# A change to a kernel

A Trainium2 kernel in Tile for eight cores. Each change is traced through the code before it is run; then its result is given, and at the end why.

## The reference

~~~python
import jax, jax.numpy as jnp
from jax import lax
import numpy as np
D_MODEL = 1024
BATCH = 1
SEQ = 256
DEPTH = 2
MLSTM_HEADS = 4
MLSTM_HEAD_DIM = D_MODEL // MLSTM_HEADS
MLSTM_WIDTH = MLSTM_HEADS * MLSTM_HEAD_DIM
MLSTM_CHUNK = 64
QK_CONV_WIDTH = 4
CONV_WIDTH = D_MODEL
SHORT_CONV_K = 3
D_FF = 3584
N_EXPERTS = 8
TOP_K = 2
N_DENSE = (DEPTH + 1) // 2
N_MOE = DEPTH // 2
ALPHA = (2 * DEPTH) ** 0.25
BETA = (8 * DEPTH) ** -0.25
LN_EPS = 1e-5
SPLIT_SIZES = (2 * MLSTM_WIDTH, MLSTM_WIDTH, MLSTM_WIDTH, MLSTM_HEADS, MLSTM_HEADS,
               CONV_WIDTH, CONV_WIDTH, CONV_WIDTH, D_MODEL, D_MODEL)
PROJ_WIDTH = sum(SPLIT_SIZES)
kernel_name = 'hybrid_mlstm_shortconv_moe_deepnorm'
def _split_points():
    pts, acc = [], 0
    for s in SPLIT_SIZES[:-1]:
        acc += s
        pts.append(acc)
    return pts
def layer_norm(x, g, b):
    xf = x.astype(jnp.float32)
    mu = xf.mean(-1, keepdims=True)
    var = jnp.square(xf - mu).mean(-1, keepdims=True)
    y = (xf - mu) * lax.rsqrt(var + LN_EPS) * g.astype(jnp.float32) + b.astype(jnp.float32)
    return y.astype(x.dtype)
def causal_depthwise_conv(u, w):
    K = w.shape[0]
    return lax.conv_general_dilated(
        u, w[:, None, :].astype(u.dtype), window_strides=(1,), padding=[(K - 1, 0)],
        dimension_numbers=('NWC', 'WIO', 'NWC'), feature_group_count=u.shape[-1])
def mlstm_chunkwise(q, k, v, i_pre, f_pre):
    Bsz, H, S, d = q.shape
    L = MLSTM_CHUNK
    nc = S // L
    f32 = jnp.float32
    lf = jax.nn.log_sigmoid(f_pre.astype(f32))
    li = i_pre.astype(f32)
    def chunks(t):
        t = t.astype(f32).reshape((Bsz, H, nc, L) + t.shape[3:])
        return jnp.moveaxis(t, 2, 0)
    qc, kc, vc, lic = chunks(q), chunks(k), chunks(v), chunks(li)
    bc = jnp.cumsum(chunks(lf), axis=-1)
    mask = jnp.tril(jnp.ones((L, L), dtype=bool))
    def step(carry, xs):
        C, n, m = carry
        qj, kj, vj, bj, lij = xs
        a = bj + m[..., None]
        Dm = bj[..., :, None] - bj[..., None, :] + lij[..., None, :]
        Dm = jnp.where(mask, Dm, -jnp.inf)
        mt = jnp.maximum(a, Dm.max(-1))
        W = jnp.exp(Dm - mt[..., None])
        scores = jnp.einsum('bhtk,bhsk->bhts', qj, kj) * W
        inter = jnp.exp(a - mt)
        num = jnp.einsum('bhts,bhsv->bhtv', scores, vj) \
            + inter[..., None] * jnp.einsum('bhtk,bhkv->bhtv', qj, C)
        den = scores.sum(-1) + inter * jnp.einsum('bhtk,bhk->bht', qj, n)
        h = num / jnp.maximum(jnp.abs(den), jnp.exp(-mt))[..., None]
        bL = bj[..., -1]
        g = bL[..., None] - bj + lij
        m_new = jnp.maximum(bL + m, g.max(-1))
        decay = jnp.exp(bL + m - m_new)
        ws = jnp.exp(g - m_new[..., None])
        kw = kj * ws[..., None]
        C_new = decay[..., None, None] * C + jnp.einsum('bhsk,bhsv->bhkv', kw, vj)
        n_new = decay[..., None] * n + kw.sum(-2)
        return (C_new, n_new, m_new), h
    init = (jnp.zeros((Bsz, H, d, d), f32), jnp.zeros((Bsz, H, d), f32), jnp.zeros((Bsz, H), f32))
    _, hs = lax.scan(step, init, (qc, kc, vc, bc, lic))
    return jnp.moveaxis(hs, 0, 2).reshape(Bsz, H, S, d)
def token_mixer(h, w_in, b_gates, conv_qk, hn_gain, conv_short, w_out):
    Bsz, S, _ = h.shape
    H, Dh, W = MLSTM_HEADS, MLSTM_HEAD_DIM, MLSTM_WIDTH
    p = h @ w_in
    qk, v, o, ig, fg, cb, cc, cx, ga, gb = jnp.split(p, _split_points(), axis=-1)
    qk = jax.nn.silu(causal_depthwise_conv(qk, conv_qk))
    q, k = jnp.split(qk, 2, axis=-1)
    heads = lambda t: t.reshape(Bsz, S, H, Dh).transpose(0, 2, 1, 3)
    i_pre = (ig + b_gates[:H]).transpose(0, 2, 1)
    f_pre = (fg + b_gates[H:]).transpose(0, 2, 1)
    hm = mlstm_chunkwise(heads(q), heads(k) * (Dh ** -0.5), heads(v), i_pre, f_pre)
    hm = hm.transpose(0, 2, 1, 3)
    mu = hm.mean(-1, keepdims=True)
    var = jnp.square(hm - mu).mean(-1, keepdims=True)
    hm = (hm - mu) * lax.rsqrt(var + LN_EPS) * hn_gain.reshape(H, Dh).astype(jnp.float32)
    y_a = jax.nn.sigmoid(o) * hm.reshape(Bsz, S, W).astype(h.dtype)
    y_b = cb * causal_depthwise_conv(cc * cx, conv_short)
    merged = jax.nn.sigmoid(ga) * y_a + jax.nn.sigmoid(gb) * y_b
    return merged @ w_out
def swiglu(h, w13, w2):
    a, b = jnp.split(h @ w13, 2, axis=-1)
    return (jax.nn.silu(a) * b) @ w2
def moe_ffn(h, w_router, w13, w2):
    Bsz, S, D = h.shape
    t = h.reshape(Bsz * S, D)
    logits = (t @ w_router).astype(jnp.float32)
    top_v, top_i = lax.top_k(logits, TOP_K)
    probs = jax.nn.softmax(top_v, axis=-1)
    gates = (jax.nn.one_hot(top_i, N_EXPERTS, dtype=jnp.float32) * probs[..., None]).sum(-2)
    out = jnp.zeros_like(t)
    for e in range(N_EXPERTS):
        out = out + gates[:, e, None].astype(t.dtype) * swiglu(t, w13[e], w2[e])
    return out.reshape(Bsz, S, D)
def setup_float32(seed: int = 0) -> dict:
    key = jax.random.key(0)
    ks = jax.random.split(key, 20)
    f32 = jnp.float32
    nrm = lambda k, shape, scale: jax.random.normal(k, shape, f32) * scale
    D, H, W, Wc = D_MODEL, MLSTM_HEADS, MLSTM_WIDTH, CONV_WIDTH
    b_gates = jnp.concatenate(
        [nrm(ks[5], (DEPTH, H), 0.1),
         jnp.linspace(3.0, 6.0, H, dtype=f32)[None, :] + nrm(ks[6], (DEPTH, H), 0.1)], axis=-1)
    return {
        'x': nrm(ks[0], (BATCH, SEQ, D), 1.0),
        'c': nrm(ks[1], (BATCH, D), 1.0),
        'w_ada': nrm(ks[2], (DEPTH, D, 6 * D), 0.5 * D ** -0.5),
        'b_ada': nrm(ks[3], (DEPTH, 6 * D), 0.02),
        'w_in': nrm(ks[4], (DEPTH, D, PROJ_WIDTH), D ** -0.5),
        'b_gates': b_gates,
        'conv_qk': nrm(ks[7], (DEPTH, QK_CONV_WIDTH, 2 * W), QK_CONV_WIDTH ** -0.5),
        'hn_gain': 1.0 + nrm(ks[8], (DEPTH, W), 0.05),
        'conv_short': nrm(ks[9], (DEPTH, SHORT_CONV_K, Wc), SHORT_CONV_K ** -0.5),
        'w_out': nrm(ks[10], (DEPTH, D, D), BETA * D ** -0.5),
        'ln_g': 1.0 + nrm(ks[11], (DEPTH, 2, D), 0.05),
        'ln_b': nrm(ks[12], (DEPTH, 2, D), 0.02),
        'dense_w13': nrm(ks[13], (N_DENSE, D, 2 * D_FF), D ** -0.5),
        'dense_w2': nrm(ks[14], (N_DENSE, D_FF, D), BETA * D_FF ** -0.5),
        'w_router': nrm(ks[15], (N_MOE, D, N_EXPERTS), D ** -0.5),
        'moe_w13': nrm(ks[16], (N_MOE, N_EXPERTS, D, 2 * D_FF), D ** -0.5),
        'moe_w2': nrm(ks[17], (N_MOE, N_EXPERTS, D_FF, D), BETA * D_FF ** -0.5),
    }
def reference_float32(x, c, w_ada, b_ada, w_in, b_gates, conv_qk, hn_gain, conv_short, w_out,
              ln_g, ln_b, dense_w13, dense_w2, w_router, moe_w13, moe_w2):
    cond = jax.nn.silu(c)
    for l in range(DEPTH):
        mod = (cond @ w_ada[l] + b_ada[l])[:, None, :]
        sh_a, sc_a, g_a, sh_f, sc_f, g_f = jnp.split(mod, 6, axis=-1)
        h = x * (1 + sc_a) + sh_a
        y = token_mixer(h, w_in[l], b_gates[l], conv_qk[l], hn_gain[l], conv_short[l], w_out[l])
        x = layer_norm(ALPHA * x + (1 + g_a) * y, ln_g[l, 0], ln_b[l, 0])
        h = x * (1 + sc_f) + sh_f
        if l % 2 == 0:
            y = swiglu(h, dense_w13[l // 2], dense_w2[l // 2])
        else:
            y = moe_ffn(h, w_router[l // 2], moe_w13[l // 2], moe_w2[l // 2])
        x = layer_norm(ALPHA * x + (1 + g_f) * y, ln_g[l, 1], ln_b[l, 1])
    return x
_drawn_inputs = setup_float32
def setup_float32(seed=0):
    import zlib
    import numpy as np
    out = dict(_drawn_inputs(seed))
    spreads = {}
    factors = {'hn_gain': 3.098}
    for name, (base, spread) in spreads.items():
        noise = np.random.default_rng([zlib.crc32(name.encode()), seed]).standard_normal(out[name].shape)
        drawn = base * np.exp(spread * noise) if base else spread * noise
        out[name] = __import__('jax').numpy.asarray(drawn.astype(out[name].dtype))
    for name, factor in factors.items():
        out[name] = (out[name] * factor).astype(out[name].dtype)
    return out
def setup_inputs():
    return {k: jnp.asarray(v).astype(jnp.bfloat16) for k, v in setup_float32(0).items()}
def reference(**inputs):
    out = reference_float32(**{k: v.astype(jnp.float32) for k, v in inputs.items()})
    return jax.tree.map(lambda v: v.astype(jnp.bfloat16), out)
~~~

## The kernel

This version passes the check below. Parts that the changes do not touch are left out, as marked.

~~~python
import numpy as np
import ml_dtypes
from concourse import mybir
import concourse.bass as bass
AF = mybir.ActivationFunctionType
ALU = mybir.AluOpType
BF = mybir.dt.bfloat16
F32 = mybir.dt.float32
I32 = mybir.dt.int32
G8 = [list(range(8))]
ALPHA = 4.0 ** 0.25
EPS = 1e-5
ALL = ("core_a", "core_b", "hbm")
SYNC = mybir.DependencyInfo(mybir.DependencyClass.Sync, mybir.DependencyReason.DATA)
def input_shard_spec():
    return {
        "hn_gain": (None, ALL),
        "conv_short": (None, None, ALL),
        "w_out": (None, ALL, None),
        "dense_w2": (None, ALL, None),
        "moe_w13": (None, "hbm", None, None),
        "moe_w2": (None, "hbm", ("core_a", "core_b"), None),
    }
def kernel(tc, ins, outs):
    nc = tc.nc
    V, S, T, P, Y = nc.vector, nc.scalar, nc.tensor, nc.gpsimd, nc.sync
# ... lines 27 to 33 left out
    io = np.tile(np.arange(1, 257, dtype=np.float32), (128, 1))
    cst_d = nc.inline_tensor(np.concatenate([eye, tri, io], 1).astype(ml_dtypes.bfloat16), name="cst_tab")
    with tc.sbuf_pool(name="wp", bufs=8) as wp, tc.sbuf_pool(name="cp", bufs=1) as cp, \
            tc.sbuf_pool(name="ap", bufs=1) as ap, \
            tc.psum_pool(name="ps", bufs=4) as ps, tc.psum_pool(name="pb", bufs=4) as pb:
        def W(shape):
            return wp.tile(shape, BF, tag="W", name="wt")
        def PS(shape, dt=F32):
            return ps.tile(shape, dt, tag="ps", name="pst")
        def PB(shape, dt=F32):
            return pb.tile(shape, dt, tag="pb", name="pbt")
        def ld(o, i, after=None):
            d = tc.keep_in_program_order(Y.dma_start(o, i))
            for ev in (after if isinstance(after, tuple) else (after,)):
                if ev is not None:
                    tc.add_manual_dep(d.ins, ev.ins.name, SYNC, reason="pace loads")
            return d
        bc = lambda c: c.unsqueeze(2).to_broadcast([128, 8, 32])
        tb = lambda c: c.unsqueeze(1).to_broadcast([128, 8, 32])
        kt = lambda t: t.rearrange("p (k t) -> p k t", k=8)
        rowsA = cp.tile([16, 128], BF, name="rowsA")
        cst = cp.tile([128, 512], BF, name="cst")
# ... lines 56 to 58 left out
        keep = tc.keep_in_program_order
        def act(*a, **k):
            return keep(S.activation(*a, **k))
        def acopy(o, i):
            return keep(S.copy(o, i))
        def preload(n):
            return keep(S.preload_act_table_set(n))
        preload("silu_and_others")
        rows = cp.tile([128, 128], BF, name="rows")
        wz = ap.tile([128, 256], BF, tag="qk3", name="wz")
        V.memset(wz[:], 0.0)
        def warm(n, rhs, w):
            po = PS([128, 256])
            for _ in range(n):
                T.matmul(po[:], w, rhs, start=True, stop=True)
        warm(20, wz[:], wz[:, 0:128])
        adaA = [None, None]
        adaB = [None, None]
        def load_ada(l, part, after=None):
            v = ins["w_ada"][l].rearrange("(k p) f -> p k f", p=128)
            if part == 0:
                adaA[l] = W([128, 8, 256])
                return ld(adaA[l][:], v[:, :, bass.ds(pid * 256, 256)], after)
            adaB[l] = W([128, 8, 512])
            return ld(adaB[l][:], v[:, :, bass.ds(pid * 512 + 2048, 512)], after)
        load_ada(0, 0)
        ld(rowsA[8:10, :], ins["b_ada"][0, bass.ds(pid * 256, 256)].rearrange("(m p) -> m p", p=128))
        xtok = ap.tile([128, 2, 1024], BF, tag="he0", name="xtok")
        ld(xtok[:], ins["x"][0].rearrange("(a p) d -> p a d", p=128))
        xown = ap.tile([32, 1024], BF, tag="yt2", name="xown")
        ld(xown[:], ins["x"][0, bass.ds(pid * 32, 32), :])
        bgs = cp.tile([128, 16], BF, name="bgs")
        ld(bgs[:], ins["b_gates"].rearrange("l g -> (l g)").partition_broadcast(128))
        cqk = cp.tile([8, 2, 256], BF, name="cqk")
        P.dma_start(cqk[:], ins["conv_qk"].rearrange("l t (j x) -> (l t) j x", j=2)[:, :, bass.ds(hd * 256, 256)])
        P.dma_start(rows[74:80, :], ins["conv_short"].rearrange("l j c -> (l j) c"))
        P.dma_start(rows[80:82, :], ins["hn_gain"][:, :])
        P.dma_start(rows[66:70, :], ins["b_ada"][0, bass.ds(pid * 512 + 2048, 512)].rearrange("(m p) -> m p", p=128))
        P.dma_start(rows[64:66, :], ins["b_ada"][1, bass.ds(pid * 256, 256)].rearrange("(m p) -> m p", p=128))
        P.dma_start(rows[70:74, :], ins["b_ada"][1, bass.ds(pid * 512 + 2048, 512)].rearrange("(m p) -> m p", p=128))
        Y.dma_start(rows[0:32, :], ins["ln_g"].rearrange("l j (k p) -> (l j k) p", p=128))
        Y.dma_start(rows[32:64, :], ins["ln_b"].rearrange("l j (k p) -> (l j k) p", p=128))
        ones = cp.tile([128, 128], BF, name="ones")
        P.memset(ones[:], 1.0)
        onesD = cp.tile([128, 128], BF, name="onesD")
        P.memset(onesD[:], 1.0 / 1024)
        onesH = cp.tile([128, 128], BF, name="onesH")
        P.memset(onesH[:], 1.0 / 256)
        onef = cp.tile([128, 256], F32, name="onef")
        P.memset(onef[:], 1.0)
        epst = cp.tile([128, 1], F32, name="epst")
        P.memset(epst[:], EPS)
        lnet = cp.tile([128, 1], F32, name="lnet")
        P.memset(lnet[:], float(np.log(EPS)))
        mixw = [{}, {}]
        def mix_g(l):
            w = mixw[l]
            w["g"] = cp.tile([128, 8, 8], BF, name="wg%d" % l)
            with nc.allow_non_contiguous_dma(reason="gate columns"):
                return ld(w["g"][:], ins["w_in"][l].rearrange("(k p) f -> p k f", p=128)[:, :, 4096:4104])
        def mix_qkv(l, s, after=None):
            w = mixw[l]
            if "qk" not in w:
                w["qk"] = W([128, 8, 768])
            ld(w["qk"][:, :, 256 * s:256 * s + 256],
               ins["w_in"][l].rearrange("(k p) f -> p k f", p=128)[:, :, bass.ds(hd * 256 + 1024 * s, 256)], after)
        def mix_r(l, s, after=None):
            w = mixw[l]
            if "r" not in w:
                w["r"] = W([128, 8, 768])
            off = (5128, 6152, 4104, 3072, 7176, 8200)[s]
            ld(w["r"][:, :, 128 * s:128 * s + 128],
               ins["w_in"][l].rearrange("(k p) f -> p k f", p=128)[:, :, bass.ds(pid * 128 + off, 128)], after)
        def mix_o(l):
            mixw[l]["o"] = ap.tile([128, 1024], BF, tag="yt3", name="wo")
            ld(mixw[l]["o"][:], ins["w_out"][l])
        dw = {}
        def load_d13(h, after=None):
            if h == 0:
                dw["13"] = W([128, 8, 896])
            w13v = ins["dense_w13"][0].rearrange("(k p) f -> p k f", p=128)
            for b in range(2):
                ld(dw["13"][:, 4 * h:4 * h + 4, 448 * b:448 * b + 448], w13v[:, 4 * h:4 * h + 4, bass.ds(pid * 448 + 3584 * b, 448)], after if b == 0 else None)
        def load_d2(h, after=None):
            if h == 0:
                dw["2"] = W([112, 4, 1024])
            ld(dw["2"][:, 2 * h:2 * h + 2], ins["dense_w2"][0].rearrange("(k p) f -> p k f", p=112)[:, 2 * h:2 * h + 2], after)
        m13 = ins["moe_w13"][0].rearrange("e (k p) f -> e p k f", p=128)
        m2 = ins["moe_w2"][0].rearrange("e (k p) f -> e p k f", p=128)
        mw = {}
        def load_moe(i, h, after=None):
            e, j = divmod(i, 3)
            if h == 0:
                mw[e, j] = W([128, 8, 896] if j < 2 else [128, 7, 1024])
            t = mw[e, j]
            if j < 2:
                ld(t[:, 4 * h:4 * h + 4, :], m13[e, :, 4 * h:4 * h + 4, bass.ds(qt * 896 + 3584 * j, 896)], after)
            elif h == 0:
                ld(t[:, 0:4, :], m2[e, :, 0:4], after)
            else:
                ld(t[:, 4:7, :], m2[e, :, 4:7], after)
        ptA = PS([128, 16], BF)
        T.transpose(ptA[:, 0:10], rowsA[0:10, :], ident[0:10, 0:10])
        cond = cp.tile([128, 8], BF, name="cond")
        act(cond[:], ptA[:, 0:8], AF.Silu)
        bA0 = cp.tile([128, 2], F32, name="bA0")
        V.tensor_copy(bA0[:], ptA[:, 8:10])
        preload("natural_log_exp_and_others")
        def allgather(o, i):
            with tc.collective(replica_groups=G8, shared_outs=[o], sems=1) as cc:
                inc = cc.remote_dma_broadcast_einops(o, i, remote_sem=cc.sems[0], repeat="R p f -> S p R f")
                cc.wait_inc(cc.sems[0], inc, acquire=[o])
        def gemv(w, n, bias, mo):
            pm = PS([128, 8])
            for m in range(n):
                for k in range(8):
                    T.matmul(pm[:, m:m + 1], w[:, k, 128 * m:128 * m + 128], cond[:, k:k + 1], start=(k == 0), stop=(k == 7))
            return V.tensor_add(mo, pm[:, 0:n], bias)
        moA0 = cp.tile([128, 2], F32, name="moA0")
        ev = gemv(adaA[0], 2, bA0[:], moA0[:])
        mgA0 = cp.tile([128, 8, 2], F32, name="mgA0")
# ... lines 180 to 206 left out
        def plus1(l, s):
            t = cp.tile([128, 8], F32, name="os%d%d" % (l, s))
            V.tensor_scalar_add(t[:], secs[l, s], 1.0)
            return t
        pq = PS([128, 2, 16], BF)
        for m in range(2):
            for j in range(2):
                T.transpose(pq[:, m, 8 * j:8 * j + 8], cqk[:, j, 128 * m:128 * m + 128], ident[0:8, 0:8])
        warm(24, wz[:], wz[:, 0:128])
        cqT = cp.tile([128, 2, 16], F32, name="cqT")
        keep(V.tensor_copy(cqT[:], pq[:]))
        bg = cp.tile([128, 4], F32, name="bg")
        keep(V.tensor_copy(bg[:], bgs[:].rearrange("p (g h) -> p g h", h=4)[:, :, bass.ds(hd, 1)].rearrange("p g h -> p (g h)")))
        wgo = [None, None]
        dgs = [None, None]
        def prep_gate(l):
            wgo[l] = cp.tile([128, 8, 2], BF, name="wgo%d" % l)
            keep(V.tensor_copy(wgo[l][:], mixw[l]["g"][:].rearrange("p k (j h) -> p k j h", h=4)[:, :, :, bass.ds(hd, 1)].rearrange("p k j h -> p k (j h)")))
        def prep_conv(l, g):
            if g == 0:
                dgs[l] = ap.tile([128, 19, 128], BF, tag="he1", name="dg")
            for m in range(2):
                for j in range(4):
                    c = 8 * g + 4 * l + j
                    keep(V.tensor_scalar_mul(dgs[l][:, m * 8 + 4 * g + j, :], ident, cqT[:, m, c:c + 1]))
        def prep_short(l):
            for j in range(3):
                keep(V.tensor_scalar_mul(dgs[l][:, 16 + j, :], ident, csh[:, 3 * l + j:3 * l + j + 1]))
        prep_conv(0, 0)
        prep_gate(0)
        os_ = {(0, 1): plus1(0, 1)}
        h0 = ap.tile([128, 8, 256], BF, tag="hc", name="h0")
        for k in range(8):
            xp = xps[k // 4][:, k % 4, :]
            if k % 8 in (0, 1, 3, 4, 6):
                V.tensor_scalar(h0[:, k, :], xp, os_[0, 1][:, k:k + 1], secs[0, 0][:, k:k + 1], ALU.mult, ALU.add)
            else:
                act(h0[:, k, :], xp, AF.Identity, bias=secs[0, 0][:, k:k + 1], scale=os_[0, 1][:, k:k + 1])
        pt = PS([128, 128], BF)
        T.transpose(pt[:, 0:82], rows[0:82, :], ident[0:82, 0:82])
        prm = cp.tile([128, 82], F32, name="prm")
        keep(V.tensor_copy(prm[:], pt[:, 0:82]))
        csh = cp.tile([128, 6], F32, name="csh")
        keep(V.tensor_scalar_mul(csh[:], prm[:, 74:80], 0.5))
        hng = cp.tile([128, 2], F32, name="hng")
        keep(V.tensor_scalar_mul(hng[:], prm[:, 80:82], 0.25))
        prep_conv(0, 1)
        prep_short(0)
        ax = [cp.tile([128, 256], BF, name="axh"), cp.tile([128, 256], BF, name="axl")]
        def split_residual(f):
            P.tensor_copy(ax[0][:], f)
            P.tensor_sub(ax[1][:], f, ax[0][:])
        xo = PS([128, 8, 32], BF)
        for k in range(8):
            T.transpose(xo[:, k, :], xown[:, 128 * k:128 * k + 128], ident[0:32, 0:32])
        xrf = cp.tile([128, 256], F32, name="xrf")
        V.tensor_scalar_mul(xrf[:], xo[:].rearrange("p k t -> p (k t)"), ALPHA)
        split_residual(xrf[:])
        def mixer(l, hr, hs, mid=None):
            w = mixw[l]
            wqk, wr, dg = w["qk"], w["r"], dgs[l]
            gps = []
            for j in range(2):
                g = PS([128, 256])
                for k in range(8):
                    T.matmul(g[:], wgo[l][:, k, 1 - j:2 - j].to_broadcast([128, 128]), hr(k), start=(k == 0), stop=(k == 7))
                gs = ap.tile([128, 256], F32, tag="gs%d" % j, name="gs")
                act(gs[:], g[:], AF.Identity, bias=bg[:, 2 * l + 1 - j:2 * l + 2 - j])
                gps.append(gs)
            fg, ig = gps
            def proj(wt, c0, m):
                pj = (PS if m % 2 else PB)([128, 256])
                for k in range(8):
                    T.matmul(pj[:], wt[:, k, c0 + 128 * m:c0 + 128 * m + 128], hr(k), start=(k == 0), stop=(k == 7))
                return pj
            na = ap.tile([128, 256], F32, tag="g0", name="na")
            V.scalar_tensor_tensor(na[:], fg[:], -1.0, fg[:], ALU.mult, ALU.min)
            act(na[:], na[:], AF.Exp)
            act(na[:], na[:], AF.Ln, bias=1.0)
            lf = ap.tile([128, 256], F32, tag="g1", name="lf")
            V.scalar_tensor_tensor(lf[:], fg[:], 0.0, na[:], ALU.min, ALU.subtract)
            Bc = ap.tile([128, 256], F32, tag="g2", name="Bc")
            V.tensor_tensor_scan(Bc[:], onef[:], lf[:], 0.0, ALU.mult, ALU.add)
            rr = ap.tile([128, 256], F32, tag="g3", name="rr")
            V.tensor_sub(rr[:], ig[:], Bc[:])
            Mc = ap.tile([128, 256], F32, tag="g4", name="Mc")
            V.tensor_tensor_scan(Mc[:], rr[:], rr[:], 0.0, ALU.max, ALU.max)
            rcol = ap.tile([128, 2], F32, tag="g5", name="rcol")
            junk = ap.tile([128, 128], F32, tag="th0", name="junk")
            for a in range(2):
                V.tensor_tensor_reduce(junk[:], rr[:, 128 * a:128 * a + 128], ident, 1.0, 0.0, ALU.mult, ALU.add, rcol[:, a:a + 1])
            us = []
            for t in range(4):
                pj = proj(wqk, 0, t)
                u = ap.tile([128, 259], BF, tag="u%d" % t, name="u")
                V.memset(u[:, 0:3], 0.0)
                V.tensor_copy(u[:, 3:259], pj[:])
                us.append(u)
            wm = []
            for a in range(2):
                n = 256 - 128 * a
                t = ap.tile([128, n], F32, tag="wm%d" % a, name="wm")
# ... lines 309 to 312 left out
            em = ap.tile([128, 256], F32, tag="g7", name="em")
# ... lines 314 to 318 left out
            for t in range(4):
# ... lines 320 to 322 left out
                s = ap.tile([128, 256], BF, tag="qk%d" % t, name="qk")
# ... lines 324 to 326 left out
            for a in range(2):
# ... lines 328 to 330 left out
                vs = ap.tile([128, 1], F32, tag="vs%d" % a, name="vs")
                vt = ap.tile([128, 256], F32, tag="vt%d" % a, name="vt")
                act(vt[:], pv[:], AF.Copy, accum_out=vs[:])
                V.tensor_scalar_mul(vs[:], vs[:], 1.0 / 256)
                v = ap.tile([128, 256], BF, tag="vc%d" % a, name="vc")
# ... lines 336 to 338 left out
            for a in range(2):
# ... lines 340 to 343 left out
                p = ap.tile([128, n], BF, tag="pT%d" % a, name="pT")
# ... lines 345 to 347 left out
            for s in range(3):
                po = proj(wr, 0, 3 + s)
                t = ap.tile([128, 256], BF, tag="th%d" % s, name="th")
# ... lines 351 to 355 left out
            gg = ap.tile([128, 256], BF, tag="gg", name="gg")
# ... lines 357 to 359 left out
            den = PS([128, 256])
            T.matmul(den[:], ones[:], pT[0][:], start=True, stop=False)
            T.matmul(den[:, 128:256], ones[:], pT[1][:], start=False, stop=True)
            nm = PB([128, 2, 256])
            for m, c0 in enumerate((eg * 128, (1 - eg) * 128)):
                T.matmul(nm[:, m, :], vc[0][:, bass.ds(c0, 128)], pT[0][:], start=True, stop=False)
                T.matmul(nm[:, m, 128:256], vc[1][:, bass.ds(c0, 128)], pT[1][:], start=False, stop=True)
            den2 = ap.tile([128, 256], F32, tag="den2", name="den2")
            act(den2[:], den[:], AF.Square)
            sq = ap.tile([128, 2, 256], BF, tag="sq", name="sq")
            act(sq[:], nm[:], AF.Square)
            dnb = ap.tile([128, 256], BF, tag="dnb", name="dnb")
            V.scalar_tensor_tensor(dnb[:], den2[:], EPS, em[:], ALU.mult, ALU.max)
            ya = ap.tile([128, 256], F32, tag="ya", name="ya")
            V.scalar_tensor_tensor(ya[:], nm[:, 0, :], hng[:, l:l + 1], gg[:], ALU.mult, ALU.mult)
            pcc = proj(wr, 0, 0)
            ms = PS([128, 256])
            T.matmul(ms[:], ident, dnb[:], start=True, stop=False)
            for m in range(2):
                T.matmul(ms[:], onesH[:], sq[:, m, :], start=False, stop=(m == 1))
            ccs = ap.tile([128, 256], BF, tag="ccs", name="ccs")
            acopy(ccs[:], pcc[:])
            rs = ap.tile([128, 256], F32, tag="rs", name="rs")
            act(rs[:], ms[:], AF.Ln)
            act(rs[:], rs[:], AF.Exp, scale=-0.5)
            pcx = proj(wr, 0, 1)
            uu = ap.tile([128, 258], BF, tag="uu", name="uu")
            V.memset(uu[:, 0:2], 0.0)
            V.tensor_mul(uu[:, 2:258], pcx[:], ccs[:])
            V.tensor_mul(ya[:], ya[:], rs[:])
            pcb = proj(wr, 0, 2)
            cbs = ap.tile([128, 256], BF, tag="cbs", name="cbs")
# ... lines 392 to 395 left out
            yb = ap.tile([128, 256], BF, tag="yb", name="yb")
            V.tensor_mul(yb[:], pu[:], cbs[:])
            mg = ap.tile([128, 256], BF, tag="mg", name="mg")
            V.tensor_add(mg[:], ya[:], yb[:])
            return mg
        def exchange(part, scale):
            yss, rvs = [], []
            pz = PB([128, 256])
            T.matmul(pz[:], ident, ax[0][:], start=True, stop=False)
            last = None
            for hf in range(2):
                ys = ap.tile([128, 8, 4, 32], BF, tag="ys%d" % hf, name="ys")
# ... lines 408 to 415 left out
                        last_s = act(dst, src, AF.Copy, scale=scale[:, d:d + 1])
                yss.append(ys)
                rvs.append(ap.tile([128, 8, 128], BF, tag="rv%d" % hf, name="rv"))
            warm(8, yss[0][:, 0:2].rearrange("p j k t -> p (j k t)"), ones[:])
            with tc.collective(replica_groups=G8, shared_outs=[r[:] for r in rvs], sems=2) as cc:
                for hf in range(2):
                    inc = cc.remote_dma_broadcast_einops(rvs[hf][:], yss[hf][:].rearrange("p j k t -> p j (k t)"), remote_sem=cc.sems[hf], rearrange="R p S f -> S p R f")
                    cc.wait_inc(cc.sems[hf], inc, acquire=[rvs[hf][:]])
            for hf in range(2):
                for r in range(8):
                    T.matmul(pz[:, 128 * hf:128 * hf + 128], ident, rvs[hf][:, r, :], start=False, stop=False)
            T.matmul(pz[:], ident, ax[1][:], start=False, stop=True)
            return pz, (last, last_s)
        def layer_norm(pz, A, B):
            zb = ap.tile([128, 256], BF, tag="zb", name="zb")
            zq = ap.tile([128, 256], BF, tag="zq", name="zq")
            V.tensor_copy(zb[:], pz[:])
            act(zq[:], pz[:], AF.Square)
            st = PS([128, 2, 32])
            for k in range(8):
                T.matmul(st[:, 0, :], onesD[:], zb[:, 32 * k:32 * k + 32], start=(k == 0), stop=(k == 7))
            for k in range(8):
                T.matmul(st[:, 1, :], onesD[:], zq[:, 32 * k:32 * k + 32], start=(k == 0), stop=(k == 7))
            mu = ap.tile([128, 32], F32, tag="mu", name="mu")
            keep(V.tensor_copy(mu[:], st[:, 0, :]))
            mu2 = ap.tile([128, 32], F32, tag="mu2", name="mu2")
            keep(V.tensor_mul(mu2[:], mu[:], mu[:]))
            vr = ap.tile([128, 32], F32, tag="vr", name="vr")
            keep(V.tensor_sub(vr[:], st[:, 1, :], mu2[:]))
            keep(V.tensor_scalar_max(vr[:], vr[:], 0.0))
            rs = ap.tile([128, 32], F32, tag="lnrs", name="lnrs")
            act(rs[:], vr[:], AF.Ln, bias=epst[:])
            act(rs[:], rs[:], AF.Exp, scale=-0.5)
            zc = ap.tile([128, 8, 32], F32, tag="zc", name="zc")
            keep(V.tensor_sub(zc[:], kt(pz[:]), tb(mu[:])))
            zA = ap.tile([128, 8, 32], F32, tag="zA", name="zA")
            keep(V.tensor_mul(zA[:], zc[:], bc(A)))
            warm(14, zq[:], ones[:])
            hb = ap.tile([128, 8, 32], BF, tag="hb", name="hb")
            keep(V.tensor_mul(zA[:], zA[:], tb(rs[:])))
            last = keep(V.tensor_add(hb[:], zA[:], bc(B)))
            return hb, zc, rs, last
        def norm_gather(pz, A, B, l, j):
            hb, zc, rs, last = layer_norm(pz, A, B)
            hg = ap.tile([128, 8, 8, 32], BF, tag="hg", name="hg")
            allgather(hg[:].rearrange("p r k t -> p r (k t)"), hb[:].rearrange("p k t -> p (k t)"))
            warm(10, hb[:].rearrange("p k t -> p (k t)"), ones[:])
            P.tensor_mul(zc[:], zc[:], tb(rs[:]))
            P.tensor_mul(zc[:], zc[:], bc(lng_a[l, j][:]))
            P.tensor_add(zc[:], zc[:], bc(lnb_a[l, j][:]))
            split_residual(zc[:].rearrange("p k t -> p (k t)"))
            return hg, last
        lng_a, lnb_a = {}, {}
        for l in range(2):
            for j in range(2):
                lng_a[l, j] = cp.tile([128, 8], F32, name="lga%d%d" % (l, j))
                P.tensor_scalar_mul(lng_a[l, j][:], lng(l, j), ALPHA)
                lnb_a[l, j] = cp.tile([128, 8], F32, name="lba%d%d" % (l, j))
                P.tensor_scalar_mul(lnb_a[l, j][:], lnb(l, j), ALPHA)
        def coefs(l, j, osc, sh):
            A = cp.tile([128, 8], F32, name="cA%d%d" % (l, j))
            V.tensor_mul(A[:], lng(l, j), osc[:])
            B = cp.tile([128, 8], F32, name="cB%d%d" % (l, j))
            V.tensor_mul(B[:], lnb(l, j), osc[:])
            V.tensor_add(B[:], B[:], sh)
            return A, B
        def contig(hg):
            hc = ap.tile([128, 8, 256], BF, tag="hc", name="hc")
            V.tensor_copy(hc[:, 0:4].rearrange("p k (r t) -> p k r t", r=8), hg[:].rearrange("p r k t -> p k r t")[:, 0:4])
            V.tensor_copy(hc[:, 4:8].rearrange("p k (r t) -> p k r t", r=8), hg[:].rearrange("p r k t -> p k r t")[:, 4:8])
            return hc
        moB0 = cp.tile([128, 4], F32, name="moB0")
        mgB0 = cp.tile([128, 8, 4], F32, name="mgB0")
        def mid0():
            gemv(adaB[0], 4, prm[:, 66:70], moB0[:])
            allgather(mgB0[:], moB0[:])
        mg = mixer(0, lambda k: h0[:, k, :], lambda k, a: h0[:, k, 128 * a:128 * a + 128], mid0)
        fB = mgB0[:].rearrange("p r m -> p (r m)")
        for s in range(4):
            secs[0, 2 + s] = fB[:, 8 * s:8 * s + 8]
        for s in (2, 4, 5):
            os_[0, s] = plus1(0, s)
        A01, B01 = coefs(0, 0, os_[0, 4], secs[0, 3])
        def wout_part(l, m):
            def f(d):
                po = (PS if d % 2 else PB)([128, 256])
                T.matmul(po[:], mixw[l]["o"][:, 128 * d:128 * d + 128], m[:], start=True, stop=True)
                return po[:]
            return f
        pz, ev = exchange(wout_part(0, mg), os_[0, 2])
        load_d2(0, ev)
        load_d2(1)
        mix_g(1)
        mix_qkv(1, 0)
        mix_qkv(1, 1)
        hg, ev = norm_gather(pz, A01[:], B01[:], 0, 0)
        mix_qkv(1, 2, ev)
        mo1 = cp.tile([128, 6], F32, name="mo1")
        mg1 = cp.tile([128, 8, 6], F32, name="mg1")
        def mod1():
            gemv(adaA[1], 2, prm[:, 64:66], mo1[:, 0:2])
            ev = gemv(adaB[1], 4, prm[:, 70:74], mo1[:, 2:6])
            allgather(mg1[:], mo1[:])
            mix_r(1, 3, ev)
            for s_ in (4, 5, 0, 1):
                mix_r(1, s_)
            prep_gate(1)
            prep_conv(1, 0)
            prep_conv(1, 1)
            prep_short(1)
        hr = lambda k, hg=hg: hg[:, :, k, :]
        preload("silu_and_others")
        gt = ap.tile([112, 4, 256], BF, tag="yt0", name="gt")
        for m in range(4):
# ... lines 530 to 533 left out
            sa = ap.tile([112, 256], F32, tag="vt%d" % (m % 2), name="sa")
# ... lines 535 to 539 left out
        f1 = cp.tile([128, 48], F32, name="f1")
# ... lines 541 to 548 left out
        def dense_part(d):
            po = (PS if d % 2 else PB)([128, 256])
            for m in range(4):
                T.matmul(po[:], dw["2"][:, m, 128 * d:128 * d + 128], gt[:, m, :], start=(m == 0), stop=(m == 3))
            return po[:]
        pz, ev = exchange(dense_part, os_[0, 5])
        wrt = cp.tile([128, 8, 8], BF, name="wrt")
# ... lines 556 to 560 left out
        def moe_next(n, after=None):
            for _ in range(n):
                if mpos[0] < 24:
                    load_moe(mpos[0] // 2, mpos[0] % 2, after)
                    mpos[0] += 1
                after = None
# ... lines 567 to 585 left out
        lg = ap.tile([128, 2, 8], F32, tag="lg", name="lg")
        V.tensor_copy(lg[:], pl[:])
        mx = ap.tile([128, 2, 8], F32, tag="mx", name="mx")
        for a in range(2):
            V.max(mx[:, a, :], lg[:, a, :])
        own = lg[:, :, bass.ds(eg * 4, 4)]
        mk = ap.tile([128, 2, 4], BF, tag="mk", name="mk")
        V.tensor_tensor(mk[:], own, mx[:, :, 1:2].to_broadcast([128, 2, 4]), ALU.is_ge)
        pp = PB([128, 2, 2, 4])
        T.matmul(pp[:, 0, 0, :], tri1, mk[:, 0, :], start=True, stop=True)
        T.matmul(pp[:, 0, 1, :], ones[:], mk[:, 0, :], start=True, stop=False)
        T.matmul(pp[:, 0, 1, :], tri1, mk[:, 1, :], start=False, stop=True)
        for a in range(2):
            T.matmul(pp[:, 1, 0, :], ones[:], mk[:, a, :], start=(a == 0), stop=(a == 1))
        posm = ap.tile([128, 2, 4], F32, tag="posm", name="posm")
        cnt = ap.tile([128, 12], I32, tag="cnt", name="cnt")
        keep(V.tensor_scalar_max(cnt[:, 0:4], pp[:, 1, 0, :], 1.0))
        keep(V.tensor_mul(posm[:], pp[:, 0], mk[:]))
        cntf = ap.tile([128, 4], F32, tag="cntf", name="cntf")
        incl = ap.tile([128, 4], F32, tag="incl", name="incl")
        base = ap.tile([128, 4], F32, tag="base", name="base")
        tfl = ap.tile([128, 2], F32, tag="tfl", name="tfl")
        def slot_bases():
            keep(V.tensor_copy(cntf[:], pp[:, 1, 0, :]))
            keep(V.tensor_tensor_scan(incl[:], onef[:, 0:4], cntf[:], 0.0, ALU.mult, ALU.add))
            keep(V.tensor_sub(base[:], incl[:], cntf[:]))
            keep(V.tensor_copy(cnt[:, 4:8], base[:]))
            for t in range(2):
                keep(V.tensor_scalar(tfl[:, t:t + 1], incl[:, 3:4], 256.5 + 128 * t, None, ALU.is_ge))
            keep(V.tensor_scalar(cnt[:, 8:10], tfl[:], 127.0, 1.0, ALU.mult, ALU.add))
            keep(V.tensor_scalar(cnt[:, 10:12], tfl[:], 1023.0, 1.0, ALU.mult, ALU.add))
        sel = {}
        def build_sel(e):
            sel[e] = ap.tile([128, 2, 256], BF, tag="g%d" % e, name="sel")
            for a in range(2):
                (P if e else V).tensor_scalar(sel[e][:, a, :], iota, posm[:, a, e:e + 1], None, ALU.is_equal)
# ... lines 622 to 624 left out
        hm = ap.tile([128, 2, 1024], BF, tag="hm", name="hm")
        for a in range(2):
            ph = PB([128, 8, 128], BF)
            for k in range(8):
                T.transpose(ph[:, k, :], hc[:, k, 128 * a:128 * a + 128], ident)
            (V.tensor_copy if a else acopy)(hm[:, a, :], ph[:].rearrange("p k c -> p (k c)"))
        def set_n(e):
            n = T.value_load(cnt[0:1, e:e + 1], min_val=1, max_val=256)
            return keep(T.move_shape([T.shape_register(e)], [[(1, n), (1, 1), (1, 1), (1, 1)]]))
        def set_c(t):
            n = T.value_load(cnt[0:1, 8 + t:9 + t], min_val=1, max_val=128)
            return keep(T.move_shape([T.shape_register(4 + t)], [[(1, n), (1, 1), (1, 1), (1, 1)]]))
        for t in range(2):
            n = S.value_load(cnt[0:1, 10 + t:11 + t], min_val=1, max_val=1024)
            last_as = S.move_shape([S.shape_register(t)], [[(1, n), (1, 1), (1, 1), (1, 1)]])
        base_r = [S.value_load(cnt[0:1, 4 + e:5 + e], min_val=0, max_val=512) for e in range(1, 4)]
        sm = ap.tile([128, 2, 1], F32, tag="sm", name="sm")
        V.tensor_add(sm[:], mx[:, :, 0:1], mx[:, :, 1:2])
        gate = ap.tile([128, 2, 4], F32, tag="gate", name="gate")
        V.scalar_tensor_tensor(gate[:], sm[:].to_broadcast([128, 2, 4]), -0.5, own, ALU.mult, ALU.add)
        act(gate[:], gate[:], AF.Tanh)
        V.tensor_scalar(gate[:], gate[:], 0.5, 0.5, ALU.mult, ALU.add)
        def dyn(ap_, r):
            return ap_.shape_from_register(r)
        he = [None] * 4
        def FX():
            fxi[0] += 1
            return fx[fxi[0] % len(fx)]
        ms_, mc_ = {}, {}
        def behind(first, f, *a, **k):
            with tc.issue_after(first.ins):
                return f(*a, **k)
        def gather(e):
            he[e] = ap.tile([128, 8, 256], BF, tag="he%d" % (e % 2), name="he")
            ms_[e] = set_n(e)
            r = T.shape_register(e)
            for q in range(4):
                pg = FX()
                for b in range(2):
                    for a in range(2):
                        behind(ms_[e], T.matmul, dyn(pg[:, b, :], r), hm[:, a, 256 * q + 128 * b:256 * q + 128 * b + 128], dyn(sel[e][:, a, :], r), start=(a == 0), stop=(a == 1))
                (V.tensor_copy if q == 3 else acopy)(he[e][:, 2 * q:2 * q + 2, :], pg[:])
        yeg = ap.tile([128, 8, 768], BF, tag="yeg", name="yeg")
        keep(P.memset(yeg[:, :, 256:512], 0.0))
        ytl = {}
        for t in range(4):
            ytl[t] = ap.tile([128, 1024], BF, tag="yt%d" % t, name="yt")
            if t > 1:
                keep(P.memset(ytl[t][:], 0.0))
        gsl = ap.tile([128, 4, 256], BF, tag="hc", name="gsl")
        sgl = {}
        def gated():
            pg_ = ap.tile([128, 2, 4], F32, tag="pg_", name="pg_")
            V.tensor_add(pg_[:], posm[:], base[:].unsqueeze(1).to_broadcast([128, 2, 4]))
            V.tensor_mul(pg_[:], pg_[:], mk[:])
            gm = ap.tile([128, 2, 4], F32, tag="gm", name="gm")
            V.tensor_mul(gm[:], gate[:], mk[:])
            s1 = ap.tile([128, 2, 2], F32, tag="s1", name="s1")
            V.tensor_reduce(s1[:, :, 0:1], pg_[:], mybir.AxisListType.X, ALU.max)
            V.tensor_reduce(s1[:, :, 1:2], pg_[:], mybir.AxisListType.X, ALU.add)
            V.tensor_sub(s1[:, :, 1:2], s1[:, :, 1:2], s1[:, :, 0:1])
            V.tensor_tensor(pg_[:], pg_[:], s1[:, :, 0:1].to_broadcast([128, 2, 4]), ALU.is_equal)
            V.tensor_mul(pg_[:], pg_[:], gm[:])
            g1 = ap.tile([128, 2, 2], F32, tag="g1s", name="g1")
            V.tensor_reduce(g1[:, :, 0:1], pg_[:], mybir.AxisListType.X, ALU.add)
            V.tensor_reduce(g1[:, :, 1:2], gm[:], mybir.AxisListType.X, ALU.add)
            V.tensor_sub(g1[:, :, 1:2], g1[:, :, 1:2], g1[:, :, 0:1])
            s1h = ap.tile([128, 2, 2], F32, tag="s1h", name="s1h")
            V.tensor_scalar(s1h[:], s1[:], -256.0, None, ALU.add)
            for a in range(2):
                sg = ap.tile([128, 2, 256], BF, tag=("g7", "gs0")[a], name="sg")
                sh_ = ap.tile([128, 2, 256], BF, tag="gs1", name="sh")
                for h in range(2):
                    sp = s1h if h else s1
                    V.tensor_scalar(sg[:, h, :], iota, sp[:, a, 0:1], g1[:, a, 0:1], ALU.is_equal, ALU.mult)
                    V.tensor_scalar(sh_[:, h, :], iota, sp[:, a, 1:2], g1[:, a, 1:2], ALU.is_equal, ALU.mult)
                P.tensor_add(sg[:], sg[:], sh_[:])
                sgl[a] = sg
        def gated_t():
            pgt = PS([128, 4, 256], BF)
            for a in range(2):
                for t in range(4):
                    T.transpose(pgt[:, t, 128 * a:128 * a + 128], sgl[a][:, t // 2, 128 * (t % 2):128 * (t % 2) + 128], ident)
            V.tensor_copy(gsl[:], pgt[:])
        def up(e, m):
            r = T.shape_register(e)
            pa = FX()
            for b, w in enumerate((mw[e, 0], mw[e, 1])):
                for k in range(8):
                    behind(ms_[e], T.matmul, dyn(pa[:, b, :], r), w[:, k, 128 * m:128 * m + 128], dyn(he[e][:, k, :], r), start=(k == 0), stop=(k == 7))
            sa = ap.tile([128, 256], F32, tag="vt%d" % (m % 2), name="sa")
            act(sa[:], pa[:, 0, :], AF.Silu)
            V.tensor_mul(gxl[e][:, m, :], sa[:], pa[:, 1, :])
        def down(e):
            r = T.shape_register(e)
            for q in range(4):
                py = FX()
                for b in range(2):
                    d = 2 * q + b
                    for m in range(7):
                        behind(ms_[e], T.matmul, dyn(py[:, b, :], r), mw[e, 2][:, m, 128 * d:128 * d + 128], dyn(gxl[e][:, m, :], r), start=(m == 0), stop=(m == 6))
                dst = yeg[:, 2 * q:2 * q + 2, bass.ds(base_r[e - 1], 256)] if e else yeg[:, 2 * q:2 * q + 2, 0:256]
                acopy(dst, py[:])
        def to_slots(t):
            pt_ = (PB if t % 2 else PS)([128, 8, 128], BF)
            for d in range(8):
                T.transpose(pt_[:, d, :], yeg[:, d, 128 * t:128 * t + 128], ident)
            src = pt_[:].rearrange("p d c -> p (d c)")
            if t < 2:
                V.tensor_copy(ytl[t][:, 0:512], src[:, 0:512])
                acopy(ytl[t][:, 512:1024], src[:, 512:1024])
            else:
                r = S.shape_register(t - 2)
                act(dyn(ytl[t][:], r), dyn(src, r), AF.Copy)
        def scatter(o_, d):
            c = slice(128 * d, 128 * d + 128)
            T.matmul(o_, ytl[0][:, c], gsl[:, 0, :], start=True, stop=False, skip_group_check=True)
            for t in (2, 3):
                for a in range(2):
                    h = slice(128 * a, 128 * a + 128)
                    behind(mc_[t - 2], T.matmul, dyn(o_[:, h], T.shape_register(2 + t)), ytl[t][:, c], dyn(gsl[:, t, h], T.shape_register(2 + t)), start=False, stop=False, skip_group_check=True)
            T.matmul(o_, ytl[1][:, c], gsl[:, 1, :], start=False, stop=True, skip_group_check=True)
        gxl = {}
        with tc.issue_after(last_as.ins):
            gather(0)
            for _ in range(3):
                fx.append(PB([128, 2, 256]))
                V.memset(fx[-1][:], 0.0)
            for e in range(4):
                gxl[e] = ap.tile([128, 7, 256], BF, tag="gx%d" % (e % 2), name="gx")
                for m in range(7):
                    up(e, m)
                    if m == 1 and e:
                        down(e - 1)
                    if m == 4 and e < 3:
                        gather(e + 1)
                    if e == 2 and m == 0:
                        gated()
                    if e == 3 and m == 0:
                        gated_t()
                    if e == 3 and m == 5:
                        mc_[0] = set_c(0)
                        mc_[1] = set_c(1)
# ... lines 768 to 772 left out
        pz = PS([128, 256])
        T.matmul(pz[:], ident, ax[0][:], start=True, stop=False)
        for hf in range(2):
            ys = ap.tile([128, 8, 4, 32], BF, tag="ys%d" % hf, name="ys")
# ... lines 777 to 787 left out
            rvs.append(ap.tile([128, 8, 128], BF, tag="rv%d" % hf, name="rv"))
# ... lines 789 to 793 left out
        for hf in range(2):
            for r in range(8):
                T.matmul(pz[:, 128 * hf:128 * hf + 128], ident, rvs[hf][:, r, :], start=False, stop=False)
        T.matmul(pz[:], ident, ax[1][:], start=False, stop=True)
        xb, _, _, _ = layer_norm(pz, lng(1, 1), lnb(1, 1))
        fp = PS([32, 8, 128], BF)
        for k in range(8):
            T.transpose(fp[:, k, :], xb[:, k, :], ident)
        fo = ap.tile([32, 1024], BF, tag="yt1", name="fo")
        V.tensor_copy(fo[:, 0:512], fp[:, 0:4].rearrange("p k c -> p (k c)"))
        acopy(fo[:, 512:1024], fp[:, 4:8].rearrange("p k c -> p (k c)"))
        fgt = W([32, 8, 768])
        fg2 = ap.tile([32, 8, 256], BF, tag="hg", name="hg")
# ... lines 807 to 814 left out
~~~

## The check

Each version is built for the chip and then run in the instruction-level simulator with its race detector on. The run must end, and the outputs must be finite and agree with the reference within bounds. A version can fail by a data race, a semaphore race, a deadlock, NaN or inf, wrong values, a read of memory that it has not written, or a refusal by the build. The simulator fills memory that was never written with NaN and refuses most reads of bytes that still belong to an earlier tile. Tile gives a tile its slot at its first write; tiles of one tag take their slots in the order in which the code first writes them, while other ready work may be reordered; a deadlock over slots is found when the kernel is built.

## Change 1, to the kernel above

~~~diff
--- before.py
+++ after.py
@@ -254,8 +254,8 @@
         prep_short(0)
         ax = [cp.tile([128, 256], BF, name="axh"), cp.tile([128, 256], BF, name="axl")]
         def split_residual(f):
-            P.tensor_copy(ax[0][:], f)
-            P.tensor_sub(ax[1][:], f, ax[0][:])
+            keep(P.tensor_copy(ax[0][:], f))
+            keep(P.tensor_sub(ax[1][:], f, ax[0][:]))
         xo = PS([128, 8, 32], BF)
         for k in range(8):
             T.transpose(xo[:, k, :], xown[:, 128 * k:128 * k + 128], ident[0:32, 0:32])
@@ -460,9 +460,9 @@
             hg = ap.tile([128, 8, 8, 32], BF, tag="hg", name="hg")
             allgather(hg[:].rearrange("p r k t -> p r (k t)"), hb[:].rearrange("p k t -> p (k t)"))
             warm(10, hb[:].rearrange("p k t -> p (k t)"), ones[:])
-            P.tensor_mul(zc[:], zc[:], tb(rs[:]))
-            P.tensor_mul(zc[:], zc[:], bc(lng_a[l, j][:]))
-            P.tensor_add(zc[:], zc[:], bc(lnb_a[l, j][:]))
+            keep(P.tensor_mul(zc[:], zc[:], tb(rs[:])))
+            keep(P.tensor_mul(zc[:], zc[:], bc(lng_a[l, j][:])))
+            keep(P.tensor_add(zc[:], zc[:], bc(lnb_a[l, j][:])))
             split_residual(zc[:].rearrange("p k t -> p (k t)"))
             return hg, last
         lng_a, lnb_a = {}, {}
@@ -717,6 +717,17 @@
             V.tensor_mul(gxl[e][:, m, :], sa[:], pa[:, 1, :])
         def down(e):
             r = T.shape_register(e)
+            if e == 3:
+                pys = [FX() for _ in range(4)]
+                for ms in (range(4), range(4, 7)):
+                    for q in range(4):
+                        for b in range(2):
+                            d = 2 * q + b
+                            for m in ms:
+                                behind(ms_[e], T.matmul, dyn(pys[q][:, b, :], r), mw[e, 2][:, m, 128 * d:128 * d + 128], dyn(gxl[e][:, m, :], r), start=(m == 0), stop=(m == 6), skip_group_check=True)
+                        if ms[0]:
+                            acopy(yeg[:, 2 * q:2 * q + 2, bass.ds(base_r[e - 1], 256)], pys[q][:])
+                return
             for q in range(4):
                 py = FX()
                 for b in range(2):
~~~

### Trace

1. Hunks in order.
   - Hunk 1: the two Pool instructions of `split_residual` get `keep(...)`. They touch `ax[0]`, `ax[1]` and the source `f`. No shape, tag or operand changes.
   - Hunk 2: three Pool instructions on `zc` in `norm_gather` get `keep(...)`. They read `rs`, `lng_a` and `lnb_a`.
   - Hunk 3: `down(e)` gets a branch for `e == 3`. It takes four PSUM tiles with `FX()`, runs the 7-step contraction in two passes (m 0 to 3, then m 4 to 6), and evacuates each tile in the second pass into `yeg`. The matmuls carry `skip_group_check=True`.

2. Hunk 1: can the kept order of the Pool instructions close a cycle? In `split_residual`, `ax[0]` is written, then `ax[1]` is computed from `f` and `ax[0]`. Program order already agrees with that data dependency. The first call takes `xrf`, written by `V.tensor_scalar_mul(xrf[:], ...)` on the line before it. The call in `norm_gather` overwrites `ax` only after the matmuls of the `exchange` that produced `pz`, and `T.matmul(pz[:], ident, ax[1][:], start=False, stop=True)` stands earlier in the code. Every wait points backwards in program order, so an order that follows the program adds no cycle.

3. Hunk 2: the chain is `tensor_mul` by `rs`, `tensor_mul` by `lng_a`, `tensor_add` of `lnb_a`, all in place on `zc`, then the split. It was already serial through `zc`. `lng_a[l, j]` and `lnb_a[l, j]` are written by Pool after the `norm_gather` definition but before its first call, so the kept instructions come after their producers. The later kept Pool instructions printed are `keep(P.memset(yeg[:, :, 256:512], 0.0))` and the `ytl` memsets, and those come after as well. All operands are SBUF tiles, which GpSimd may access. Semaphores still come from Tile. Nothing wrong here.

4. Hunk 3, indices. `base_r` holds three values, for e = 1, 2, 3, so `base_r[e - 1]` with e = 3 is `base_r[2]`, the same operand as in the old line. For q = 0..3 and b = 0, 1, d = 2q + b runs 0..7, and column block `128 * d` reaches 1024, the width of the `[128, 7, 1024]` tile. m runs 0..6 over `gxl[3]`, whose shape is `[128, 7, 256]`. All are in range. The left-out lines 768 to 772 presumably hold the `down(3)` call; its exact place is not visible.

5. Do four `FX()` calls give four different tiles? `FX` returns `fx[fxi[0] % len(fx)]`. The initial list is set in left-out lines, but `gather(0)` already takes modulo `len(fx)` before the appends, so at least one tile exists. Three `PB([128, 2, 256])` tiles are appended in the `for _ in range(3)` loop, giving at least four. Four consecutive indices modulo four or more are distinct, if the list holds distinct tiles. Reuse after `up(3, 6)` is an ordinary access hazard on a tile that Tile tracks.

6. What does one tile occupy? The appended tiles are `[128, 2, 256]` fp32: 2 × 256 × 4 = 2048 bytes, exactly one PSUM bank per partition. So `pys[q][:, 0, :]` and `pys[q][:, 1, :]` are the two halves of one bank, on all four quadrants.

7. Does splitting the contraction keep the sum? Take q = 0, with n the token count of expert 3.
   - Pass 1, b = 0: m = 0 has `start=(m == 0)` true and overwrites columns 0..n-1 of half 0, setting their bits. m = 1, 2, 3 add. Half 0 holds the sum of m 0..3.
   - Pass 1, b = 1: m = 0 again has start true, on half 1 of the same bank. The Trainium skill's PSUM page states that such a first matmul clears the written bits of the whole 2 KiB bank in the quadrants that it writes, whichever bytes it covers, while data remain. So the bits of half 0 go clear though its partial sum is still there. m = 1, 2, 3 then add into half 1.
   - Pass 1 goes on to q = 1, 2, 3 in other banks, with the same pattern.

8. Pass 2, q = 0, b = 0: m = 4 has start false and finds the bits of half 0 clear. A matmul without start overwrites where the bit is clear, so the sum of m 0..3 is replaced by the m = 4 product, and bits are set. m = 5 and 6 add. Half 0 ends as the sum of m 4..6 only. For b = 1 the bits set in pass 1 remain, since no start has come after, so m = 4..6 add correctly and half 1 holds all seven terms.

9. The middle trip q = 2 (d = 4, 5) and the last trip q = 3 (d = 6, 7) repeat it: d = 0, 2, 4, 6 lose m 0..3 and d = 1, 3, 5, 7 are right. Could another order save it? TensorE matmuls complete in program order, as the Trainium skill's TensorE page says, and a reordering that put b = 0's second pass ahead of b = 1's start would go against the order in which the code writes one tile. In the old loop b = 0 runs all of m 0..6 before b = 1 starts, so clearing its bits afterwards was harmless.

10. Does any check stop it? `skip_group_check=True` asks that the group check be skipped on these matmuls, so a refusal is unlikely. The same flag is passed in `scatter`, but there each printed chain issues one start, on its full `o_`, and no second start falls between its passes. The flag does not change the bits.

11. How does the failure show? The lost sums are replaced by finite products, so there is no NaN. `acopy(yeg[:, 2 * q:2 * q + 2, ...], pys[q][:])` follows both halves' last matmul for that q, so its read is ordered by a tracked dependency. Columns beyond n were memset to 0.0 or hold earlier finite data, as in the old loop. No race or unwritten read comes from the printed lines.

12. Size of the error: expert 3 of each group of four loses 4 of 7 terms in half of its output features, for every token routed to it. That goes through gating and `scatter` into the final layer norm. The bounds are not printed, so a lenient bound or a small expert load is the only doubt. About a quarter of the tokens' expert choices fall there, too much to look like rounding.

13. Weighing: hunks 1 and 2 close without a fault. Hunk 3 has one that occurs on every schedule: the second start in a shared bank clears the first half's bits between its two passes. The forecast is finite but wrong outputs.

Verdict before the run: it gives wrong values (chance of passing: 5 in 100).

### Result

The version gave wrong values.

~~~text
AssertionError: relative error 5.195690e-02 > 2e-2
assert 0.05195690432221846 < 0.02
~~~

## Trying a fix

Steps 7 to 9 found it: the relative error 5.195690e-02 above 2e-2 fits sums of m 4 to 6 alone at even `d`. A repair must give each `pys[q]` bank one start, before both halves' passes; every other printed group closes before the next start.

~~~diff
--- before.py
+++ after.py
@@ -725,5 +725,5 @@
                             d = 2 * q + b
                             for m in ms:
-                                behind(ms_[e], T.matmul, dyn(pys[q][:, b, :], r), mw[e, 2][:, m, 128 * d:128 * d + 128], dyn(gxl[e][:, m, :], r), start=(m == 0), stop=(m == 6), skip_group_check=True)
+                                behind(ms_[e], T.matmul, dyn(pys[q][:, b, :], r), mw[e, 2][:, m, 128 * d:128 * d + 128], dyn(gxl[e][:, m, :], r), start=(m == 0 and b == 0), stop=(m == 6), skip_group_check=True)
                         if ms[0]:
                             acopy(yeg[:, 2 * q:2 * q + 2, bass.ds(base_r[e - 1], 256)], pys[q][:])
~~~

The start at b = 0 clears the bits of the whole bank. The first matmul at b = 1 then finds clear bits in its own columns and overwrites, and both halves keep their bits for pass 2. The risk is an order that puts b = 1 ahead of the start, but both first matmuls write the same `pys[q]` bank, so code order should stand. No count or space changes. Chance of passing: 91 in 100.

The patched version passed the check.

The run confirms that one start per bank restores the sums; the patched version was not run on a chip. The patch cures the fault and keeps the two passes. It relies on the b = 0 start being issued ahead of the b = 1 matmuls: Tile adds nothing beyond queue order between two TensorE accesses to one bank of one tile, and the run passed with the order that was built. Hunks 1 and 2 were not tested alone. "every other printed group closes before the next start" is false: `pz` in `exchange` stays open over the starts of `wout_part` and `dense_part`, in other banks. "A repair must give each `pys[q]` bank one start" is too strict: a bank of its own for each half, or a bank set to 0.0 first with no start at all, would also keep the sums on trn2. The printed code shows no other place to mend.

## Why change 1 failed

The rule comes from the Trainium skill's PSUM page: a first matmul clears the written bits of its whole 2 KiB bank in the quadrants it writes, and keeps the data. Before the change half 0 ran all its seven terms before half 1's start, and half 1 ran all of its terms after it, so the clearing met only a finished sum. A chip would be harmed too: that page gives this clearing as measured on trn2, with no error raised.

The trace in hindsight. Steps 6 to 8 decided it, and they hold: one bank per tile, the clearing start at b = 1, and the overwrite at m = 4.

Step 4 on the call of `down(3)` and step 5 on the initial `fx` list rested on left-out lines. Step 11's finite data beyond column n rested on them too, for the tiles of the initial list. Step 12's "About a quarter of the tokens' expert choices" assumed even routing over the eight experts, which no printed line shows. The result settles that step's doubt about the bounds: the error is about 2.6 times the allowed one. It also settles step 10: neither the build nor the simulator refused. The patched version keeps hunks 1 and 2 and passes, in line with steps 2 and 3.

To carry over. When a contraction is split into passes over several accumulators, check whether two of them share a PSUM bank and quadrant: a start in one between the other's passes clears the bits of that partial sum, and the next matmul without a start overwrites it. While such sums are open together in disjoint columns, let only the first matmul issued there carry the start, or on trn2 set the bank to 0.0 first and use no start. A sum that is already complete is not harmed by a later start outside its own columns.
